# A change to a kernel

A Trainium2 kernel in raw Bass. Each change is traced through the code before it is run; then its result is given, and at the end why.

## The inputs

From the reference program:

~~~python
D_MODEL = 2048
BATCH = 1
SEQ = 256
DEPTH = 1
GRID_W = 64
CTX_LEN = 256
EPS = 1e-6
POOL_GROUPS = 4
POOL_WINDOWS = (2, 4, 8, 16)
POOL_W = D_MODEL // 2
POOL_GC = POOL_W // POOL_GROUPS
POOL_OUT = D_MODEL // POOL_GROUPS
FOUR_GROUPS = 4
FOUR_W = D_MODEL // 2
FOUR_GC = FOUR_W // FOUR_GROUPS
D_SSD = D_MODEL
HEAD_DIM = 64
SSD_HEADS = D_SSD // HEAD_DIM
SSD_GROUPS = 4
HEADS_PER_GROUP = SSD_HEADS // SSD_GROUPS
D_STATE = 128
CONV_W = 5
CHUNK = 128
D_FF = ((8 * D_MODEL // 3 + 255) // 256) * 256
XBC = D_SSD + 2 * SSD_GROUPS * D_STATE
SSD_IN = XBC + 2 * SSD_HEADS
Z_OFF = SSD_IN
POOL_OFF = Z_OFF + D_SSD
FOUR_OFF = POOL_OFF + POOL_W
GATE_OFF = FOUR_OFF + FOUR_W
N_IN = GATE_OFF + 3 * D_MODEL
HG_HEADS = 8
HG_DK = 128
HG_DV = 128
HG_WIDTH = HG_HEADS * HG_DV
HG_CHUNK = 32
ATT_HEADS = 8
ATT_KV_HEADS = 2
HEAD_DIM_2 = 128
ATT_WIDTH = ATT_HEADS * HEAD_DIM_2
WINDOW = 128
ATT_BLOCK = 128
ROPE_THETA = 10000.0
D_MIX = HG_WIDTH + ATT_WIDTH
N_MOD = 6
def setup_inputs(seed=0):
    out = dict(first_inputs(seed))
    for name, value in second_inputs(seed + 1).items():
        if name != "x":
            out[name + "_2"] = value
    return out
def setup_inputs(seed=0):
    import zlib
    import numpy as np
    out = dict(_drawn_inputs(seed))
    spreads = {}
    factors = {'ctx': 5.317,
     'c_ctx': 5.081,
     'b_ada': 4.435,
     'norm_mix_w': 3.353,
     'norm_ffn_w': 3.632,
     'conv_b': 24.079,
     'd_skip': 200.0,
     'ssd_norm_w': 6.153,
     'pool_scale': 6.631,
     'ctx_2': 4.243,
     'b_mod_2': 5.572,
     'norm_mix_g_2': 6.013,
     'norm_ffn_g_2': 3.948,
     'hg_norm_g_2': 7.739,
     'q_norm_g_2': 8.0,
     'k_norm_g_2': 8.0,
     'attn_sink_2': 8.0}
    for name, (base, spread) in spreads.items():
        noise = np.random.default_rng([zlib.crc32(name.encode()), seed]).standard_normal(out[name].shape)
        drawn = base * np.exp(spread * noise) if base else spread * noise
        out[name] = __import__('jax').numpy.asarray(drawn.astype(out[name].dtype))
    for name, factor in factors.items():
        out[name] = (out[name] * factor).astype(out[name].dtype)
    return out
~~~

## The kernel

This version passes the check below. Parts that the changes do not touch are left out, as marked.

~~~python
from contextlib import ExitStack
import concourse.bass as bass
from concourse import mybir
ALU = mybir.AluOpType
ACT = mybir.ActivationFunctionType
AX = mybir.AxisListType
F32 = mybir.dt.float32
F32R = mybir.dt.float32r
P = 128
D = 2048
KT = D // P
T = 256
# ... lines 13 to 19 left out
NEG = -1e30
WAYS = 4
# ... lines 22 to 24 left out
for _n, _w in [("b_ada", 96), ("norm_mix_w", 16), ("norm_ffn_w", 16), ("conv_w", 120), ("conv_b", 24),
               ("d_skip", 32), ("ssd_norm_w", 16), ("pool_scale", 16), ("final_norm_w", 16), ("c", 16),
               ("c_ctx", 16), ("c_2", 16), ("c_ctx_2", 16), ("b_mod_2", 96), ("norm_mix_g_2", 16),
               ("norm_ffn_g_2", 16), ("hg_lb_2", 32), ("hg_norm_g_2", 1), ("q_norm_g_2", 1),
               ("k_norm_g_2", 1), ("attn_sink_2", 8), ("a_log", 1), ("dt_bias", 1)]:
    _small(_n, _w)
NSMALL = sum(w for _, w in SMALL.values())
QT = KT // 4
# ... lines 33 to 39 stand in the diff
class Tile:
    def __init__(self, kind, idx, n, total, ring, bank=None):
        self.kind, self.idx, self.n, self.total, self.ring, self.last, self.bank = kind, idx, n, total, ring, None, bank
class Plan:
    def __init__(self):
        self.beats, self.pieces, self.tiles = [], [], {}
        self.jobs, self.posts, self.turns = [], [], False
        self.pace, self.flow = [2.0, 5.0], [0.0, 0.0]
        self.back, self.modded = iter(()), set()
        self.lins, self.aux = "lin3", "aux_b"
    def add(self, *beat):
        self.beats.append(beat)
    def step(self):
        while self.jobs:
            if next(self.jobs[0], "end") != "end":
                if self.turns:
                    self.jobs.append(self.jobs.pop(0))
                return True
            self.jobs.pop(0)
        return False
# ... lines 60 to 65 left out
        for _ in self.back:
            pass
    def need(self, layer, j):
        while (layer, j) not in self.modded:
            assert next(self.back, "end") != "end" or (layer, j) in self.modded
# ... lines 71 to 86 left out
    def lin(self, kind, idx, srcs, n, width=P, ntok=1):
        t = self.tiles[kind, idx] = Tile(kind, idx, n, sum(WIDTH[s[0]] // width for s in srcs), self.lins)
        g, cost = 0, n * ntok if ntok > 1 else n
        for s in srcs:
            for p, w in self.cut(*s):
                self.add("use", p)
                a = 0
                for k in range(w // width):
                    g += 1
                    before = len(self.beats)
                    mark = len(self.beats)
                    self.flowed(cost, g)
                    if len(self.beats) > before or k == w // width - 1:
                        self.beats.insert(mark, ("mm", t, p, a, k + 1, g - (k + 1 - a), k == w // width - 1))
                        a = k + 1
                t.last = p
        self.add("ev_" + kind, t)
        return t
# ... lines 105 to 125 left out
def segments(s, n, *beat):
    for _ in range(n):
        s.add(*beat)
        yield
# ... lines 130 to 178 left out
def schedule():
# ... lines 180 to 197 left out
        for _ in range(2):
# ... lines 199 to 209 left out
        s.posts.append((5, lambda g=g: s.add("silu", 16 + g)))
        s.posts.append((14, lambda g=g: s.add("btok", g)))
        conv(20 + g)
        s.posts.append((3, lambda g=g: s.add("silu", 20 + g)))
# ... lines 214 to 240 left out
    s.pace[1] = 4.7
# ... lines 242 to 244 left out
        (p, _), = s.cut("w_pool", n)
# ... lines 246 to 289 left out
        s.pace[0] = 6.5
# ... lines 291 to 296 left out
    s.pace[0] = 1.2
    def values(p, first, n):
        s.lin("val", (p, first, n), [("w_in2_i", p, i) for i in range(2)], T, T, n)
    def gates(h, d):
        s.lin("fg", (h, d), [("w_in2_s", 8 + 8 * d + h)], 512)
    values(0, 0, 2)
    s.finish()
    s.add("norm2", 0)
    for i in (1, 4, 7):
        s.posts.append((i, lambda: s.add("norm2", 0)))
# ... lines 307 to 313 stand in the diff
    def hgrn(h):
# ... lines 315 to 320 stand in the diff
            if h + d:
                gates(h, d)
            if h < 4:
                s.add("x3", 2 * h + d)
        while h and done[h - 1] < 3:
            s.step()
# ... lines 327 to 378 stand in the diff
    s.aux = "aux_2"
    s.add("end", 8)
    for m in range(16):
        s.lin("res", ("out2b", m), [("w_out_2", m, 1)], T)
    s.drain()
    s.add("end", 7)
# ... lines 385 to 390 left out
class Marks:
    def __init__(self):
        self.sems, self.count, self.table, self.last, self.dry = {}, {}, {}, {}, True
    def up(self, name, *key, n=1):
        self.count[name] = self.count.get(name, 0) + n
        self.table[(name, *key)] = self.count[name]
        self.last[self.engine] = name, self.count[name]
        return self.sems[name], n
    def at(self, name, *key):
        if name == "fence":
            return [x for n, v in self.table[("fence", *key)].values() for x in (self.sems[n], v)] if not self.dry else []
        if self.dry:
            return self.sems[name], 0
        return self.sems[name], self.table[(name, *key)]
    def fence(self, i):
# ... lines 406 to 412 left out
class Buf:
    def __init__(self, t, sem=None, after=None):
        self.t, self.sem, self.holder, self.after = t, sem, None, after
class Slots:
    def __init__(self, marks):
        self.where, self.before, self.left, self.marks = {}, {}, {}, marks
    def claim(self, buf, *key):
        if key not in self.where:
            self.where[key], self.before[key] = buf, buf.holder
            buf.holder = key
        return self.where[key].t
    def take(self, ring, *key):
        if key not in self.where:
            ring.append(ring.pop(0))
            self.claim(ring[-1], *key)
        return self.where[key].t
    def buf(self, *key):
        return Blank() if self.marks.dry and key not in self.where else self.where[key].t
    def sem(self, *key):
        return "raw0" if self.marks.dry and key not in self.where else self.where[key].sem
    def free(self, *key, by):
        self.left[key] = by if isinstance(by, list) else [by]
    def freed(self, *key):
        held = self.before[key]
        marks = self.left.get(held) if held else ([self.where[key].after] if self.where[key].after else [])
        if self.marks.dry:
            return []
        return [x for m in marks for x in self.marks.at(*m)]
# ... lines 441 to 443 left out
    def wait_ge(self, *pairs):
        for sem, value in zip(pairs[::2], pairs[1::2]):
            if value > self.seen.get(id(sem), 0):
                self.e.wait_ge(sem, value)
                self.seen[id(sem)] = value
# ... lines 449 to 472 left out
def program(nc, A, out, ctx):
    def sb(name, n, dt=F32, stack=ctx):
        return stack.enter_context(nc.sbuf_tensor(name, [P, n], dt))
    M = Marks()
    for name in SEMS:
        M.sems[name] = ctx.enter_context(nc.semaphore(f"s_{name}"))
    up, at = M.up, M.at
    S = Slots(M)
# ... lines 481 to 485 left out
    ident, ones, triF, triB, rotm = (cst[:, i * P:(i + 1) * P] for i in range(5))
# ... lines 487 to 492 left out
    e_eps = misc[:, 0:1]
# ... lines 494 to 505 left out
    def carve(n, dt=F32):
        names[0] += 1
        return sb(f"t{names[0]}", n, dt, scopes[-1])[:, :]
    def carve3(k, n, dt=F32):
        return carve(k * n, dt).rearrange("p (k n) -> p k n", k=k)
    def pair(k, n):
        return [carve3(k, n, F32R) for _ in range(2)]
    def ring(n, make, after=None):
        return [Buf(make(), None, after) for _ in range(n)]
# ... lines 515 to 556 left out
    gt = ring(4, lambda: carve(T), f2)
# ... lines 558 to 564 left out
    f3, f4, f5, f6, f7 = (("fence", i) for i in range(3, 8))
# ... lines 566 to 571 left out
    F = [ffn_memory(f3), None]
    mod_memory((0, 5), f3, 2, 2)
    mod_rings[1, 0], accs[1, 0] = mod_rings[0, 5], accs[0, 5]
    c2sq = ring(1, lambda: carve(PIECE), f3)
    c2tmp = [Buf(c2sq[0].t[:, i * T:(i + 1) * T], None, ("norm_a", "c2")) for i in range(2)]
    c2rs = carve(T)
    rs3 = mod_rings[0, 5][0].t[:, 0:T]
# ... lines 579 to 595 stand in the diff
    wtm = carve(2 * P).rearrange("p (a n) -> p a n", a=2)
    sqh = wtm.rearrange("p a n -> p (a n)")
    Sd = [carve(P) for _ in range(2)]
# ... lines 599 to 614 stand in the diff
    scope()
    F[1] = ffn_memory(f7)
    mod_memory((1, 5), f7, 2, 1)
    leave()
    leave()
    ffn_tmp = [[Buf(b.t, None, after) for b in F[i]["tp"]] for i, after in ((0, f3), (1, f7))]
    for i in range(2):
# ... lines 622 to 628 stand in the diff
    streams = ((cin, rstd0[:, 0:T], CTX), (xR, rstd0[:, T:2 * T], LAT))
    plan = schedule()
    pieces, beats = plan.pieces, ahead(plan)
    def sm(name, i=0, n=None):
        o, w = SMALL[name]
        return small[:, o + i:o + i + (w - i if n is None else n)]
# ... lines 635 to 638 left out
    def done(t):
        return at("used", t.last)
# ... lines 641 to 648 left out
    def sp(e):
        g = Seen(e)
        M.engine = "sp"
        e.dma_start(small[:, :], A["small"]).then_inc(*up("small_in", n=16))
        e.dma_start(cst[:, :], A["consts"]).then_inc(*up("cst_in", n=16))
        def ada(c, k):
# ... lines 655 to 657 left out
            e.dma_start(b, A["w_ada_s"][c, k]).then_inc(*up(S.sem("ada", c, k), "ada", c, k, n=16))
        def stage(p):
            name, idx, lo_, hi_ = pieces[p]
            src = A[name]
            for i in idx:
                src = src[i]
            b = S.take(raws, "raw", p)
            S.free("raw", p, by=("lo", p))
            g.wait_ge(*S.freed("raw", p))
            e.dma_start(b[:, 0:hi_ - lo_], src[:, lo_:hi_]).then_inc(*up(S.sem("raw", p), "raw", p, n=16))
        def store():
# ... lines 669 to 671 left out
            e.wait_ge(M.sems["stored"], 64)
        run(beats, {"ada": ada, "stage": stage, "store": store})
    def pool(e):
        g = Seen(e)
        M.engine = "pool"
# ... lines 677 to 699 left out
        def hg_in():
            g.wait_ge(*at(*f5))
            for d in range(2):
                e.memset(cumc[d][:, T - d * T:T - d * T + 1], 0.0)
                e.memset(cuml[d][:, d * T:d * T + 1], 0.0)
            for d in range(2):
                ins = e.memset(KE[d], 0.0)
            ins.then_inc(*up("zero"))
        run(beats, {"mod": mod, "pf_load": pf_load, "ctx2": ctx2, "hg_in": hg_in})
    def pe(e):
        g = Seen(e)
        M.engine = "pe"
        def mm(o, l, r, start=True, stop=True):
            return e.matmul(o, l, r, start=start, stop=stop)
        def rms_sum(bank, sq, name, i, n, of=16):
# ... lines 715 to 744 left out
        def rms_in(v):
            for i in range(KT):
# ... lines 747 to 751 left out
                sq = S.buf("sq", f"in{v}", i // 4)
# ... lines 753 to 770 left out
        def inputs(t, k):
# ... lines 772 to 779 left out
            if t.kind in ("hq", "aq", "fg"):
                return at("norm_v", "n2h", k if t.kind == "fg" else 15)
            if t.kind == "val":
                return at("norm_v", "n2h", k) if t.idx[1] + t.idx[2] > 2 else at("norm_v", "c2h", 15)
            if t.kind == "res" and t.idx[1] == 0:
                stage = t.idx[0]
# ... lines 786 to 792 stand in the diff
            return []
        def product(t, p, a, b, g0, last):
            if t.kind in ("tok", "val", "vtok"):
                return by_tokens(t, p, a, b, g0, last)
# ... lines 797 to 859 left out
        def turn(ps, src, n, idn=ident):
# ... lines 861 to 900 left out
        def ssd(gr):
# ... lines 902 to 945 left out
            for h in range(8):
                S.claim(pb, "decay", gr, h)
                g.wait_ge(*S.freed("decay", gr, h), *at("dt_v", "acsT"), *at("init_v", "identR"))
                for d in range(2):
                    rs, o = d * 32 + 8 * gr + h, pb.t[:, d * T:(d + 1) * T]
# ... lines 951 to 1027 left out
        def hgrn(h):
# ... lines 1029 to 1040 left out
            g.wait_ge(*S.freed("S", h), *at("hg_a", "ktk", h), *at("val_a", h // 2, 0))
# ... lines 1042 to 1047 left out
            for d in range(2):
                S.take(rings["aux_c"], "sc", h, d)
                g.wait_ge(*S.freed("sc", h, d), *at("hg_a", "KE", h, d, 7), *at("hg_v", "Ql", h, d))
                p_ = S.buf("sc", h, d)
# ... lines 1052 to 1059 stand in the diff
            ps = S.buf("o", h)[:, 0:T]
            g.wait_ge(*S.freed("o", h), *at("hg_v", "W2", h), *at("hg_v", "Qi", h, 1), *at("val_a", h // 2, 1))
            for i in range(2):
                mm(ps, S.buf("vt", h // 2)[:, 2 + i, hc], W2[:, i, :], i == 0, False)
            mm(ps, Sd[0], Qi[0], False, False)
            mm(ps, Sd[1], Qi[1], False, True).then_inc(*up("hg_pe", "o", h))
            yield
# ... lines 1067 to 1098 stand in the diff
            for i in range(2):
                S.take(rings["aux_c"], "pT", h, i)
                ps = S.buf("pT", h, i)
                g.wait_ge(*S.freed("pT", h, i), *at("at_v", "p", h, i))
                turn(lambda c: ps[:, c * P:(c + 1) * P], lambda c: way_sc[w][:, i, c * P:(c + 1) * P], 4).then_inc(*up("at_pe", "pT", h, i))
# ... lines 1104 to 1106 left out
            g.wait_ge(*S.freed("ao", h), *at("at_a", "pT", h, 1), *at("val_a", "v", 1))
            for c in range(4):
                v = S.buf("ev", "v", c // 2)[:, c % 2 * T + kv * P:c % 2 * T + (kv + 1) * P]
                ins = mm(ps, v, way_pT[w][:, c, :], c == 0, c == 3)
# ... lines 1111 to 1117 stand in the diff
        fn = e.activation
        def square(ring, name, i, x, n, scale=1.0):
            S.take(ring, "sq", name, i)
            g.wait_ge(*S.freed("sq", name, i))
            fn(S.buf("sq", name, i)[:, 0:n], x, ACT.Square, scale=scale).then_inc(*up("sq_a", name, i))
        def root(name, o, n, width, end=15):
            g.wait_ge(*at("rms_pe", name, end), *at("init_v", "eps"))
            fn(o, S.buf("rms", name)[:, 0:n], ACT.Sqrt, scale=1.0 / width, bias=e_eps).then_inc(*up("norm_a", name))
        g.wait_ge(*at("small_in"))
        for v, name in enumerate(("c", "c_ctx", "c_2", "c_ctx_2")):
            fn(csil[:, v, :], sm(name), ACT.Silu).then_inc(*up("silu_a", v))
        e.dma_start(xR, A["xT"]).then_inc(*up("x_in", n=16))
        e.dma_start(cin, A["ctxT"]).then_inc(*up("ctx_in", n=16))
        def rms_in(v):
            x, rs, _ = streams[v]
            g.wait_ge(*at("x_in" if v else "ctx_in"))
            for i in range(4):
                S.take(sqs0, "sq", f"in{v}", i)
                g.wait_ge(*S.freed("sq", f"in{v}", i))
                sq = S.buf("sq", f"in{v}", i).rearrange("p (k n) -> p k n", k=4)
                fn(sq, x[:, 4 * i:4 * i + 4, :], ACT.Square).then_inc(*up("sq_a", f"in{v}", i))
            g.wait_ge(*at("rms_pe", f"in{v}", 3), *at("init_v", "eps"))
            fn(rs, S.buf("rms", f"in{v}")[:, 0:T], ACT.Sqrt, scale=1.0 / D, bias=e_eps).then_inc(*up("norm_a", f"in{v}"))
        def ada_sum(c):
            g.wait_ge(*at("ada_sum", c), *(at("ada_pe", "tr", c - 2) if c > 1 else ()))
            fn(rows[c % 2][0:2, :], banks[3 + c % 2].t[0:2, :], ACT.Copy).then_inc(*up("start_a", "row", c))
        def ada_h(c):
            for v, (x, _, cols) in enumerate(streams):
                g.wait_ge(*at("start_v", "n", v), *at("start_v", "a", c, 1 - v))
                for k in range(2 * c, 2 * c + 2):
                    fn(x[:, k, :], x[:, k, :], ACT.Identity, scale=avec[:, 1 - v, k:k + 1], bias=mv[:, 0, 6 - 6 * v, k:k + 1]).then_inc(
                        *up("start_a", "x", v, k))
            for v, (x, _, cols) in enumerate(streams):
                q = slice(2 * c, 2 * c + 2)
                g.wait_ge(*at("start_a", "x", v, 2 * c + 1))
                fn(hT[0][:, q, cols], x[:, q, :], ACT.Copy).then_inc(*up("start_a", "h", v, c))
        def stage(p):
# ... lines 1155 to 1157 left out
            g.wait_ge(*at(S.sem("raw", p), "raw", p), *S.freed("split", p))
            fn(S.buf("split", p)[0][:, 0:n], S.buf("raw", p)[:, 0:n], ACT.Copy).then_inc(*up("hi", p))
        def silu(m):
# ... lines 1161 to 1163 left out
            fn(CT[:, m - 20:m - 19, :] if m >= 20 else c, c, ACT.Silu, bias=sm("conv_b", m, 1)).then_inc(*up("conv_a", m))
# ... lines 1165 to 1202 left out
        def ssd(gr):
# ... lines 1204 to 1210 left out
            for h in range(8):
# ... lines 1212 to 1215 left out
                for d in range(2):
                    for q in range(2):
                        c, rs = slice(d * T + q * P, d * T + (q + 1) * P), d * 32 + 8 * gr + h
# ... lines 1219 to 1242 left out
        def ev_tok(t):
            dst = pvl if t.idx < 2 else fv
# ... lines 1245 to 1326 left out
        def ev_val(t):
# ... lines 1328 to 1330 left out
            for i in range(n // 2):
                a = first + 2 * i
                g.wait_ge(*done(t), *S.freed("vt", p))
                fn(S.buf("vt", p)[:, a:a + 2, :], S.buf("ps", t, i).rearrange("p (q n) -> p q n", q=2), ACT.Copy).then_inc(*up("val_a", p, a // 2))
                S.free("ps", t, i, by=("val_a", p, a // 2))
        def hg_lb():
            g.wait_ge(*at("hg_v", "lb_d"))
            fn(lbv, lbv, ACT.Exp).then_inc(*up("hg_a", "lb"))
        def ev_fg(t):
# ... lines 1340 to 1342 left out
            g.wait_ge(*done(t), *S.freed("f", h, d))
            fn(S.buf("f", h, d), S.buf("ps", t), ACT.Sigmoid).then_inc(*up("hg_a", "f", h, d))
            S.free("ps", t, by=("hg_a", "f", h, d))
        def hg_gates(h):
            for d in range(2):
                g.wait_ge(*at("hg_v", "kk", h, d))
                fn(S.buf("f", h, d), S.buf("f", h, d), ACT.Ln).then_inc(*up("hg_a", "ln", h, d))
                fn(kk[d][:, T:512], kk[d][:, T:512], ACT.Ln, scale=-1.0).then_inc(*up("hg_a", "lk", h, d))
        def ev_hq(t):
# ... lines 1352 to 1354 left out
            g.wait_ge(*done(t), *S.freed("q", h))
            fn(S.buf("q", h), S.buf("ps", t)[:, 0:T], ACT.Silu).then_inc(*up("hg_a", "q", h))
            S.free("ps", t, by=("hg_a", "q", h))
        def ev_hgg(t):
# ... lines 1359 to 1361 left out
            g.wait_ge(*done(t), *S.freed("gg", h))
            fn(S.buf("gg", h), S.buf("ps", t)[:, 0:T], ACT.Silu).then_inc(*up("hg_a", "gg", h))
            S.free("ps", t, by=("hg_a", "gg", h))
        def hgrn(h):
            for d in range(2):
                o = 1 if d == 0 else 0
                g.wait_ge(*at("hg_v", "cumc", h, d), *at("zero"))
                if h:
                    g.wait_ge(*at("hg_v", "cat", h - 1))
                fn(ke[d], cumc[d][:, o:o + T], ACT.Exp).then_inc(*up("hg_a", "ke", h, d))
            yield
# ... lines 1373 to 1384 stand in the diff
                if h:
                    g.wait_ge(*at("hg_pe", "o", h - 1))
                fn(Qi[d], c0[:, o:o + T], ACT.Exp).then_inc(*up("hg_a", "Qi", h, d))
            keys_of(0)
            g.wait_ge(*at("hg_pe", "keT", h), *(at("hg_pe", "S", h - 1) if h else ()))
            for d in range(2):
                ins = fn(ktk[d], S.buf("keT", h)[:, 2 * d * P:(2 * d + 2) * P].rearrange("p (i n) -> p i n", i=2), ACT.Copy)
            ins.then_inc(*up("hg_a", "ktk", h))
# ... lines 1393 to 1400 left out
            fn(sqh, S.buf("o", h)[:, 0:T], ACT.Square).then_inc(*up("hg_a", "sq", h))
            yield
            g.wait_ge(*at("hg_pe", "hsq", h), *at("init_v", "eps"))
            fn(rsh, S.buf("hsq", h)[:, 0:T], ACT.Sqrt, scale=1.0 / P, bias=e_eps).then_inc(*up("hg_a", "rs", h))
            S.free("hsq", h, by=("hg_a", "rs", h))
        def ev_kraw(t):
            i = t.idx
            S.take(evf[0], "ev", "kraw", i)
            g.wait_ge(*done(t), *S.freed("ev", "kraw", i))
            fn(S.buf("ev", "kraw", i), S.buf("ps", t), ACT.Copy).then_inc(*up("at_a", "kraw", i))
            S.free("ps", t, by=("at_a", "kraw", i))
        def ev_vtok(t):
            for i in range(2):
                S.take(evf[1], "ev", "v", i)
                g.wait_ge(*done(t), *S.freed("ev", "v", i))
                fn(S.buf("ev", "v", i), S.buf("ps", t, i), ACT.Copy).then_inc(*up("val_a", "v", i))
# ... lines 1417 to 1454 stand in the diff
                b, o = 8 * i, way_st[w]
                sc = way_sc[w][:, i, :]
                g.wait_ge(*at("at_v", "max", h, i))
                fn(sc, sc, ACT.Exp, bias=o[:, b + 1:b + 2], accum_out=o[:, b + 2:b + 3]).then_inc(*up("at_a", "p", h, i))
# ... lines 1459 to 1469 stand in the diff
        run(beats, {"rms_in": rms_in, "ada_sum": ada_sum, "ada_h": ada_h, "stage": stage, "silu": silu, "btok": btok, "xtok": xtok, "ev_dt": ev_dt, "dt": dt, "ssd": ssd, "ev_z": ev_z,
# ... lines 1471 to 1477 stand in the diff
        tt, ts = e.tensor_tensor, e.tensor_scalar
        def stt(o, a, s, b, op0, op1):
            return e.scalar_tensor_tensor(out=o, in0=a, scalar=s, in1=b, op0=op0, op1=op1)
        def scaled(o, sc, layer, norm, after=()):
            g.wait_ge(*at("mod_v", "mv", layer, sc), *at("small_in"))
            return stt(o, mv[:, layer, sc, :], 1.0, sm(norm), ALU.add, ALU.mult)
        e.memset(e_eps, EPS).then_inc(*up("init_v", "eps"))
# ... lines 1485 to 1507 left out
        def norm_in(v):
            x, rs, _ = streams[v]
            g.wait_ge(*at("norm_a", f"in{v}"))
            e.reciprocal(rs, rs).then_inc(*up("start_v", "rs", v))
            g.wait_ge(*at("start_v", "rs", v))
            tt(x, x, rs.unsqueeze(1).to_broadcast([P, KT, T]), ALU.mult).then_inc(*up("start_v", "n", v))
        def ada_tr(c):
# ... lines 1515 to 1522 left out
            for v in range(2):
                stt(avec[:, v, ks], mv[:, 0, 1 + 6 * v, ks], 1.0, sm("norm_mix_w", 2 * c, 2), ALU.add, ALU.mult).then_inc(
# ... lines 1525 to 1556 left out
        def modsum(layer, j, half, _):
            bias = "b_ada" if layer == 0 else "b_mod_2"
# ... lines 1559 to 1842 left out
        def ctx2(_):
# ... lines 1844 to 1850 left out
            def came(k):
# ... lines 1852 to 1877 left out
        def hg_lb():
# ... lines 1879 to 1897 left out
        def hg_gates(h):
# ... lines 1899 to 1918 left out
            for d in range(2):
                lk = kk[d][:, T:512]
                g.wait_ge(*at("hg_v", "cuml", h, d), *at("hg_a", "lk", h, d))
                tt(lk, lk, cuml[d][:, 1 - d:T + 1 - d], ALU.subtract).then_inc(*up("hg_v", "lk", h, d))
        def hgrn(h):
# ... lines 1924 to 1927 left out
            def keys_of(d):
                c0, o = cuml[d], 1 if d == 0 else 0
# ... lines 1930 to 1937 left out
                ts(Ql[d][:, 2, :], c0[:, o:o + T][:, far], c0[:, P:P + 1], None, ALU.subtract).then_inc(*up("hg_v", "dq", h, d))
                g.wait_ge(*at("hg_a", "Ql", h, d))
                tt(Ql[d][:, 0:2, :], Ql[d][:, 0:2, :], S.buf("q", h).rearrange("p (a n) -> p a n", a=2), ALU.mult)
                tt(Ql[d][:, 2, :], Ql[d][:, 2, :], S.buf("q", h)[:, far], ALU.mult).then_inc(*up("hg_v", "Ql", h, d))
                g.wait_ge(*at("hg_a", "Qi", h, d))
# ... lines 1943 to 1956 left out
            g.wait_ge(*at("hg_pe", "sc", h, 0), *(at("hg_pe", "hsq", h - 1) if h else ()))
            tt(W2[:, 0, 0:P], pa[:, 0:P], triF, ALU.mult)
            tt(W2[:, 1, P:T], pa[:, 256:384], triF, ALU.mult)
            e.tensor_copy(W2[:, 0, P:T], pa[:, P:T]).then_inc(*up("hg_v", "sc", h, 0))
            S.free("sc", h, 0, by=("hg_v", "sc", h, 0))
            g.wait_ge(*at("hg_pe", "sc", h, 1))
            e.tensor_copy(W2[:, 1, 0:P], pb_[:, 0:P])
            tt(wtm[:, 0], pb_[:, 256:384], triB, ALU.mult)
            tt(wtm[:, 1], pb_[:, P:T], triB, ALU.mult).then_inc(*up("hg_v", "sc", h, 1))
            S.free("sc", h, 1, by=("hg_v", "sc", h, 1))
            g.wait_ge(*at("hg_v", "sc", h, 1))
# ... lines 1968 to 1971 left out
            g.wait_ge(*at("hg_a", "rs", h))
            e.reciprocal(rsh, rsh).then_inc(*up("hg_v", "rs", h))
            g.wait_ge(*at("hg_v", "rs", h))
            stt(rsh, S.buf("o", h)[:, 0:T], sm("hg_norm_g_2"), rsh, ALU.mult, ALU.mult).then_inc(*up("hg_v", "on", h))
            S.free("o", h, by=("hg_v", "on", h))
            g.wait_ge(*at("hg_v", "on", h), *at("hg_a", "gg", h))
            tt(cat[:, h, :], rsh, S.buf("gg", h), ALU.mult).then_inc(*up("hg_v", "cat", h))
        def at_in():
# ... lines 1980 to 2021 stand in the diff
                g.wait_ge(*at("at_v", "max0", h, i))
                ts(o[:, b + 1:b + 2], o[:, b:b + 1], snk, -1.0, ALU.max, ALU.mult).then_inc(*up("at_v", "max", h, i))
            yield
            for i in range(2):
                b = 8 * i
                g.wait_ge(*at("at_a", "sink", h, i))
                tt(o[:, b + 4:b + 5], o[:, b + 2:b + 3], o[:, b + 3:b + 4], ALU.add).then_inc(*up("at_v", "den", h, i))
                g.wait_ge(*at("at_v", "den", h, i))
                e.reciprocal(o[:, b + 4:b + 5], o[:, b + 4:b + 5]).then_inc(*up("at_v", "inv", h, i))
                g.wait_ge(*at("at_v", "inv", h, i))
                ts(sc[:, i, :], sc[:, i, :], o[:, b + 4:b + 5], None, ALU.mult).then_inc(*up("at_v", "p", h, i))
# ... lines 2033 to 2035 left out
            g.wait_ge(*at("at_pe", "ao", h))
            e.tensor_copy(sc[:, 0, 0:T], S.buf("ao", h)[:, 0:T]).then_inc(*up("at_v", "o", h))
            S.free("ao", h, by=("at_v", "o", h))
            g.wait_ge(*at("at_a", "cat", 8 + h))
            tt(hT[1][:, 8 + h, CTX], sc[:, 0, 0:T], hT[0][:, 8 + h, CTX].bitcast(F32), ALU.subtract).then_inc(*up("at_v", "cat", 8 + h))
        run(beats, {"ada": ada, "norm_in": norm_in, "ada_tr": ada_tr, "ada_h": ada_h, "begin": begin,
# ... lines 2042 to 2048 stand in the diff
        M.count = {}
        if dry:
            for engine in (sp, pool, act, dve, pe):
                engine(Dry())
# ... lines 2053 to 2069 left out
def constants():
# ... lines 2071 to 2086 left out
    def box(n, w):
        k = np.arange(n)
        lo, hi = np.clip(k - w // 2, 0, n), np.clip(k + w - w // 2, 0, n)
        return ((k[None] >= lo[:, None]) & (k[None] < hi[:, None])) / (hi - lo)[:, None]
    pm = np.stack([(np.kron(box(T // 64, w), box(64, w)) - np.eye(T)).T for w in (2, 4, 8, 16)])
    pm = pm.reshape(4, 2, P, T).transpose(2, 0, 1, 3)
    inv = np.float32(10000.0) ** (-np.arange(32, dtype=np.float32) / np.float32(32))
# ... lines 2094 to 2102 stand in the diff
def layout(v):
    import numpy as np
    v = {k: np.asarray(a) for k, a in v.items()}
    o = {}
    tile = lambda a: np.ascontiguousarray(a[0].T.reshape(KT, P, T).transpose(1, 0, 2)).reshape(P, KT * T)
# ... lines 2108 to 2112 left out
    col = lambda a: a.reshape(-1, P).T
# ... lines 2114 to 2163 left out
~~~

## The check

Each version is built for the chip and then run in the instruction-level simulator with its race detector on. The run must end, and the outputs must be finite and agree with the reference within bounds. A version can fail by a data race, a semaphore race, a deadlock, NaN or inf, wrong values, a read of memory that it has not written, or a refusal by the build. The simulator fills memory that was never written with NaN and refuses most reads of bytes that still belong to an earlier tile.

## Change 1, to the kernel above

~~~diff
--- before.py
+++ after.py
@@ -33,7 +33,6 @@
 FIRST = ("dt", 0), ("conv", 16), ("conv", 17), ("conv", 18), ("conv", 19), ("conv", 0)
 FIRST_BANK = 7, 0, 1, 2, 5, 6
 NST = 8
-EARLY = 1, 1, 1, 2, 2, 2, 2, 5
 WIDTH = {"w_first": len(FIRST) * QT * P, "w_in_s": 2048, "w_in_t": 2048, "w_pool": 1024, "w_fourier": 1024, "w_ssd_out": 2048,
          "w_out": 2048, "w_ffn_gu": 2048, "w_ffn_down": 2816, "w_in2_i": 2048, "w_in2_s": 2048, "w_in2_v": 2048,
          "w_out_2": 1024, "w_gu_2": 2048, "w_down_2": 2816}
@@ -307,7 +306,7 @@
     s.posts.append((9, lambda: s.add("end", 5)))
     gates(0, 0)
     s.back = mods(s, 1, [2, 3, 4])
-    s.pace[:] = [3.2, 4.2]
+    s.pace[:] = [2.8, 4.4]
     s.aux = "aux_c"
     s.add("hg_in")
     done = [0] * 8
@@ -315,6 +314,9 @@
         for done[h] in range(1, 9):
             s.add("hgrn", h)
             yield
+            if done[h] in (1, 2, 4, 5):
+                s.add("prep", "q", h)
+                yield
     for h in range(8):
         s.finish(1)
         for d in range(2):
@@ -327,52 +329,35 @@
         s.add("hg_gates", h)
         s.lin("hq", h, [("w_in2_s", h)], T)
         s.lin("hgg", h, [("w_in2_s", 32 + h)], T)
+        s.lin("aq", h, [("w_in2_s", 40 + h)], T)
         if h == 0:
             values(0, 2, 2)
         elif h % 2 and h < 7:
             values((h + 1) // 2, 0, 4)
         s.jobs.append(hgrn(h))
+    s.pace[0] = 2.0
     for i in range(2):
         s.lin("kraw", i, [("w_in2_s", 48 + i)], 512)
+        s.jobs.append(segments(s, 4, "prep", "k", i))
     s.lin("vtok", 0, [("w_in2_v", 0), ("w_in2_v", 1)], T, T, 4)
     s.finish()
     s.add("end", 6)
     s.add("at_in")
-    keyed = set()
-    def keys(i):
-        yield from segments(s, 2, "keys", i)
-        s.add("keys", i)
-        keyed.add(i)
-    busy, raw = {}, []
+    busy = [False] * WAYS
     def attend(h):
-        for n in range(10):
-            while n == 5 and len(keyed) < 2:
-                yield
+        for n in range(6):
             s.add("attend", h)
-            if n == 1:
-                raw.remove(h)
-            if n < 9:
-                yield
-        busy[(h + 2) % WAYS] = False
-    def way_keys(i):
-        busy[i] = True
-        yield from keys(i)
-        busy[i] = False
-    s.jobs.extend([way_keys(0), way_keys(1)])
-    s.turns, s.pace[0] = True, 1.4
+            if n < 5:
+                yield
+        busy[h % WAYS] = False
+    s.need(1, 2)
+    s.turns, s.pace[0] = True, 0.95
     for h in range(8):
-        while len(raw) == 3:
+        while busy[h % WAYS]:
             s.step()
-        raw.append(h)
-        s.lin("aq", h, [("w_in2_s", 40 + h)], T)
-        w = (h + 2) % WAYS
-        while busy.get(w):
-            s.step()
-        busy[w] = True
+        busy[h % WAYS] = True
         s.jobs.append(attend(h))
-        for m in range(sum(EARLY[:h]), sum(EARLY[:h + 1])):
-            if m == 0:
-                s.need(1, 2)
+        for m in (2 * h, 2 * h + 1):
             s.lin("res", ("out2a", m), [("w_out_2", m, 0)], T)
     s.finish()
     s.turns = False
@@ -579,17 +564,20 @@
     leave()
     scope()
     mod_memory((1, 2), f5, 2, 1)
-    cat = carve3(8, T)
+    cat, qp = carve3(8, T), carve3(8, T)
+    ropec, ropes = carve(T), carve(T)
     rs2 = cat[:, 7, :]
     evf = [ring(2, lambda: carve(512), f5) for _ in range(2)]
     scope()
-    KE = [carve3(8, T) for _ in range(2)]
+    KE = [carve3(12, P) for _ in range(2)]
     evq, evg = ring(1, lambda: carve(T), f5), ring(2, lambda: carve(T), f5)
     kk = [carve(512) for _ in range(2)]
     cumc = [carve(T + 1) for _ in range(2)]
     cuml = [carve(T + 1) for _ in range(2)]
     ktk = [carve3(2, P) for _ in range(2)]
-    Ql = [KE[0][:, 5:8, 0:P], KE[1][:, 0:3, P:T]]
+    Ql = [KE[d][:, 9:12, :] for d in range(2)]
+    qt = carve3(2, 512)
+    prepared = Buf(qt, None, f5)
     Qi = [carve(T) for _ in range(2)]
     W2 = carve3(2, T)
     ke = [W2[:, d, :] for d in range(2)]
@@ -599,16 +587,11 @@
     rsh = W2[:, 0, :]
     leave()
     scope()
-    ropec, ropes = carve(T), carve(T)
-    amask = carve3(2, 512)
-    rawq = ring(3, lambda: carve(T), f6)
-    way_sc, way_pT = [], []
-    way_qp, way_st = [], []
-    for _ in range(WAYS):
-        way_sc.append(carve3(2, 512))
-        way_pT.append(carve3(4, T))
-        way_qp.append(carve(T))
-        way_st.append(carve(16))
+    amask = carve3(2, T)
+    way_sc = [carve3(2, 512) for _ in range(WAYS)]
+    way_pT = [carve3(4, T) for _ in range(WAYS)]
+    sq2 = [Buf(way_pT[0][:, i, :], None, ("fence", 8)) for i in range(3)]
+    way_st = [carve(16) for _ in range(WAYS)]
     ways = [Buf(i, None, f6) for i in range(WAYS)]
     leave()
     leave()
@@ -622,7 +605,7 @@
         for n, b in enumerate(F[i]["tp"]):
             b.after = ("norm_v", f"ffn{i}", 12 + n)
     n2_tmp = [Buf(b.t, None, f4) for b in F[0]["tp"]]
-    sq_rings = {"out": gt[0:3], "down01": F[0]["sq"], "n2": F[0]["sq"], "out2b": [Buf(b.t, None, ("fence", 8)) for b in rawq]}
+    sq_rings = {"out": gt[0:3], "down01": F[0]["sq"], "n2": F[0]["sq"], "out2b": sq2}
     acc_bufs = {st: [Buf(a, None, f) for a in accs[st]] for st, f in (((0, 2), f2), ((0, 5), f3), ((1, 2), f5), ((1, 5), f7))}
     acc_bufs[1, 0] = acc_bufs[0, 5]
     CTX, LAT, ALL = slice(0, T), slice(T, 512), slice(0, 512)
@@ -786,7 +769,7 @@
                 if stage == "out":
                     return at("merge_v", "split", k)
                 if stage == "out2a":
-                    return at("at_v", "cat", 7)
+                    return at("at_v", "cat", k)
                 if stage == "out2b":
                     return at("at_v", "cat", 8 + k)
                 return at("ffn_v", "hid", int(stage[4]), int(stage[5]) * HF + k)
@@ -1052,8 +1035,8 @@
                 for j in range(8):
                     a = j // 4
                     col = 32 * j if a == d else 256 + 32 * (j % 4)
-                    mm(p_[:, col:col + 32], KE[d][:, j, a * P:(a + 1) * P], Ql[d][:, a, 32 * (j % 4):32 * (j % 4) + 32])
-                ins = mm(p_[:, P - d * P:T - d * P], KE[d][:, 4 - d, d * P:(d + 1) * P], Ql[d][:, 2, :])
+                    mm(p_[:, col:col + 32], KE[d][:, j + a, :], Ql[d][:, a, 32 * (j % 4):32 * (j % 4) + 32])
+                ins = mm(p_[:, P - d * P:T - d * P], KE[d][:, 4, :], Ql[d][:, 2, :])
                 ins.then_inc(*up("hg_pe", "sc", h, d))
             yield
             S.take(rings["aux_c"], "o", h)
@@ -1067,32 +1050,23 @@
             S.take(rings["aux_c"], "hsq", h)
             g.wait_ge(*S.freed("hsq", h), *at("hg_a", "sq", h))
             mm(S.buf("hsq", h)[:, 0:T], ones, sqh).then_inc(*up("hg_pe", "hsq", h))
-        def head_sum(key, w, n):
+        def prep(what, i):
+            key, n = (what, i), T if what == "q" else 512
+            yield
             S.take(rings["aux_c"], "hn", *key)
             g.wait_ge(*S.freed("hn", *key), *at("at_a", "sq", *key))
-            mm(S.buf("hn", *key)[:, 0:n], ones, way_sc[w][:, 0, 0:n]).then_inc(*up("at_pe", "hn", *key))
-        def rotate(key, src):
+            mm(S.buf("hn", *key)[:, 0:n], ones, qt[:, 0, 0:n]).then_inc(*up("at_pe", "hn", *key))
+            yield
+            yield
             S.take(rings["aux_c"], "rot", *key)
             g.wait_ge(*S.freed("rot", *key), *at("at_v", "hn", *key))
-            mm(S.buf("rot", *key)[:, 0:T], rotm, src).then_inc(*up("at_pe", "rot", *key))
-        def keys(i):
-            yield
-            head_sum(("k", i), i, 512)
-            yield
-            rotate(("k", i), S.buf("ev", "kraw", i)[:, T:512])
+            mm(S.buf("rot", *key)[:, 0:T], rotm, qp[:, i, :] if what == "q" else S.buf("ev", "kraw", i)[:, T:512]).then_inc(*up("at_pe", "rot", *key))
         def attend(h):
-            w, kv = (h + 2) % WAYS, h // 4
-            yield
-            head_sum(("q", h), w, T)
-            yield
-            yield
-            rotate(("q", h), way_pT[w][:, 0, :])
-            yield
-            yield
+            w, kv = h % WAYS, h // 4
             for i in range(2):
                 S.take(rings["aux_c"], "s", h, i)
-                g.wait_ge(*S.freed("s", h, i), *at("at_v", "rope", "q", h), *at("at_v", "rope", "k", 0), *at("at_v", "rope", "k", 1))
-                mm(S.buf("s", h, i), way_qp[w][:, i * P:(i + 1) * P], S.buf("ev", "kraw", kv)).then_inc(*up("at_pe", "s", h, i))
+                g.wait_ge(*S.freed("s", h, i), *at("at_v", "rope", "q", h), *at("at_v", "rope", "k", kv))
+                mm(S.buf("s", h, i), qp[:, h, i * P:(i + 1) * P], S.buf("ev", "kraw", kv)).then_inc(*up("at_pe", "s", h, i))
             yield
             yield
             yield
@@ -1111,7 +1085,7 @@
             ins.then_inc(*up("at_pe", "ao", h))
         run(beats, {"ada": ada, "ada_sum": ada_sum, "ada_tr": ada_tr, "rms_in": rms_in, "mm": product, "pool": pooled, "modsum": modsum, "btok": btok, "xtok": xtok, "dt": dt, "ssd": ssd,
                     "pool_fourier": pool_fourier, "ev_res": ev_res, "ctx2": ctx2, "norm2": norm2, "hgrn": hgrn,
-                    "keys": keys, "attend": attend, "end": M.fence})
+                    "prep": prep, "attend": attend, "end": M.fence})
     def act(e):
         g = Seen(e)
         M.engine = "act"
@@ -1373,12 +1347,14 @@
             def keys_of(d):
                 c0, lk = cuml[d], kk[d][:, T:512]
                 g.wait_ge(*at("hg_v", "lk", h, d), *at("zero"), *(at("hg_pe", "sc", h - 1, 1) if h else ()))
+                flat_ = KE[d].rearrange("p j n -> p (j n)")
                 for j in range(8):
                     if d == 0:
-                        n, bi = slice(P if j > 4 else 0, 32 * (j + 1)), c0[:, 32 * j:32 * j + 1]
+                        a, b, bi = P if j > 4 else 0, 32 * (j + 1), c0[:, 32 * j:32 * j + 1]
                     else:
-                        n, bi = slice(32 * j, P if j < 3 else T), c0[:, 32 * (j + 1):32 * (j + 1) + 1]
-                    fn(KE[d][:, j, n], lk[:, n], ACT.Exp, bias=bi).then_inc(*up("hg_a", "KE", h, d, j))
+                        a, b, bi = 32 * j, P if j < 3 else T, c0[:, 32 * (j + 1):32 * (j + 1) + 1]
+                    o = P * j if (j < 4 or d == 0 and j == 4) else P * j
+                    fn(flat_[:, o + a:o + b], lk[:, a:b], ACT.Exp, bias=bi).then_inc(*up("hg_a", "KE", h, d, j))
                 g.wait_ge(*at("hg_v", "dq", h, d))
                 fn(Ql[d], Ql[d], ACT.Exp).then_inc(*up("hg_a", "Ql", h, d))
                 o = 1 if d == 0 else 0
@@ -1417,38 +1393,31 @@
                 S.free("ps", t, i, by=("val_a", "v", i))
         def at_in():
             g.wait_ge(*at(*f6))
-            e.dma_start(ropec, A["ropec"]).then_inc(*up("rc_in", n=16))
-            e.dma_start(ropes, A["ropes"]).then_inc(*up("rs_in", n=16))
             e.dma_start(amask.rearrange("p t n -> p (t n)"), A["amask"]).then_inc(*up("am_in", n=16))
             for h in range(8):
                 g.wait_ge(*at("hg_v", "cat", h), *done_of("vtok", 0))
                 fn(hT[0][:, h, CTX], cat[:, h, :], ACT.Copy).then_inc(*up("at_a", "cat", h))
+        def hg_in():
+            g.wait_ge(*at(*f4))
+            e.dma_start(ropec, A["ropec"]).then_inc(*up("rc_in", n=16))
+            e.dma_start(ropes, A["ropes"]).then_inc(*up("rs_in", n=16))
         def ev_aq(t):
             h = t.idx
-            S.take(rawq, "rawq", h)
-            S.free("rawq", h, by=("at_v", "hn", "q", h))
-            g.wait_ge(*done(t), *S.freed("rawq", h))
-            fn(S.buf("rawq", h), S.buf("ps", t)[:, 0:T], ACT.Copy).then_inc(*up("at_a", "q", h))
+            g.wait_ge(*done(t), *at(*f4))
+            fn(qp[:, h, :], S.buf("ps", t)[:, 0:T], ACT.Copy).then_inc(*up("at_a", "q", h))
             S.free("ps", t, by=("at_a", "q", h))
-        def head(key, w, src, came, n):
-            S.claim(ways[w], "way", *key)
-            S.free("way", *key, by=("at_v", "rope", *key) if key[0] == "k" else ("at_v", "cat", 8 + key[1]))
-            g.wait_ge(*came, *S.freed("way", *key))
-            fn(way_sc[w][:, 0, 0:n], src, ACT.Square).then_inc(*up("at_a", "sq", *key))
+        def prep(what, i):
+            key, n = (what, i), T if what == "q" else 512
+            S.claim(prepared, "way", *key)
+            S.free("way", *key, by=("at_v", "rope", *key))
+            g.wait_ge(*at("at_a", "q" if what == "q" else "kraw", i), *S.freed("way", *key))
+            fn(qt[:, 0, 0:n], qp[:, i, :] if what == "q" else S.buf("ev", "kraw", i), ACT.Square).then_inc(*up("at_a", "sq", *key))
             yield
             g.wait_ge(*at("at_pe", "hn", *key), *at("init_v", "eps"))
-            fn(way_sc[w][:, 1, 0:n], S.buf("hn", *key)[:, 0:n], ACT.Sqrt, scale=1.0 / P, bias=e_eps).then_inc(*up("at_a", "rs", *key))
+            fn(qt[:, 1, 0:n], S.buf("hn", *key)[:, 0:n], ACT.Sqrt, scale=1.0 / P, bias=e_eps).then_inc(*up("at_a", "rs", *key))
             S.free("hn", *key, by=("at_a", "rs", *key))
-        def keys(i):
-            yield from head(("k", i), i, S.buf("ev", "kraw", i), at("at_a", "kraw", i), 512)
-            yield
-            yield
         def attend(h):
-            w = (h + 2) % WAYS
-            yield from head(("q", h), w, S.buf("rawq", h), at("at_a", "q", h), T)
-            yield
-            yield
-            yield
+            w = h % WAYS
             yield
             snk = sm("attn_sink_2", h, 1)
             for i in range(2):
@@ -1459,11 +1428,11 @@
                 fn(o[:, b + 3:b + 4], snk, ACT.Exp, bias=o[:, b + 1:b + 2]).then_inc(*up("at_a", "sink", h, i))
             yield
             yield
-            yield
             for i in range(2):
                 g.wait_ge(*at("at_pe", "pT", h, i))
                 fn(way_pT[w][:, :, i * P:(i + 1) * P], S.buf("pT", h, i).rearrange("p (c n) -> p c n", c=4), ACT.Copy).then_inc(*up("at_a", "pT", h, i))
                 S.free("pT", h, i, by=("at_a", "pT", h, i))
+            yield
             yield
             g.wait_ge(*at("at_v", "o", h), *done_of("vtok", 0))
             fn(hT[0][:, 8 + h, CTX], way_sc[w][:, 0, 0:T], ACT.Copy).then_inc(*up("at_a", "cat", 8 + h))
@@ -1471,7 +1440,7 @@
                     "ev_tok": ev_tok, "pool_fourier": pool_fourier, "ev_gate": ev_gate, "ev_res": ev_res, "ffn_in": ffn_in,
                     "ev_gate_f": ev_gate_f, "ev_up_f": ev_up_f, "ctx2": ctx2, "norm2": norm2, "ev_val": ev_val, "hg_lb": hg_lb,
                     "ev_fg": ev_fg, "hg_gates": hg_gates, "ev_hq": ev_hq, "ev_hgg": ev_hgg, "hgrn": hgrn, "ev_kraw": ev_kraw,
-                    "ev_vtok": ev_vtok, "at_in": at_in, "ev_aq": ev_aq, "keys": keys, "attend": attend, "end": M.fence})
+                    "ev_vtok": ev_vtok, "at_in": at_in, "hg_in": hg_in, "ev_aq": ev_aq, "prep": prep, "attend": attend, "end": M.fence})
     def dve(e):
         g = Seen(e)
         M.engine = "dve"
@@ -1980,42 +1949,38 @@
             for h in range(8):
                 g.wait_ge(*at("at_a", "cat", h))
                 tt(hT[1][:, h, CTX], cat[:, h, :], hT[0][:, h, CTX].bitcast(F32), ALU.subtract).then_inc(*up("at_v", "cat", h))
-        def head(key, w, src, gname, dst, n):
-            rs4 = way_sc[w][:, 1, 0:n]
+        def prep(what, i):
+            key, n = (what, i), T if what == "q" else 512
+            x, rs = qp[:, i, :] if what == "q" else S.buf("ev", "kraw", i), qt[:, 1, 0:n]
+            yield
+            yield
             g.wait_ge(*at("at_a", "rs", *key))
-            e.reciprocal(rs4, rs4).then_inc(*up("at_v", "rs", *key))
+            e.reciprocal(rs, rs).then_inc(*up("at_v", "rs", *key))
             g.wait_ge(*at("at_v", "rs", *key))
-            stt(dst, src, sm(gname), rs4, ALU.mult, ALU.mult).then_inc(*up("at_v", "hn", *key))
-        def rope(key, w, src, dst):
-            a, b = way_pT[w][:, 1, :], way_pT[w][:, 2, :]
+            stt(x, x, sm("q_norm_g_2" if what == "q" else "k_norm_g_2"), rs, ALU.mult, ALU.mult).then_inc(*up("at_v", "hn", *key))
+            yield
+            x = x if what == "q" else x[:, T:512]
+            a, b = (qt[:, v, 0:T] for v in range(2))
             g.wait_ge(*at("at_v", "hn", *key), *at("rc_in"), *at("rs_in"))
-            tt(a, src, ropec, ALU.mult).then_inc(*up("at_v", "ra", *key))
+            tt(a, x, ropec, ALU.mult).then_inc(*up("at_v", "ra", *key))
             g.wait_ge(*at("at_pe", "rot", *key))
             tt(b, S.buf("rot", *key)[:, 0:T], ropes, ALU.mult).then_inc(*up("at_v", "rb", *key))
             S.free("rot", *key, by=("at_v", "rb", *key))
             g.wait_ge(*at("at_v", "rb", *key))
-            tt(dst, a, b, ALU.add).then_inc(*up("at_v", "rope", *key))
-        def keys(i):
-            kT = S.buf("ev", "kraw", i)
-            yield
-            head(("k", i), i, kT, "k_norm_g_2", kT, 512)
-            yield
-            rope(("k", i), i, kT[:, T:512], kT[:, T:512])
+            tt(x, a, b, ALU.add).then_inc(*up("at_v", "rope", *key))
         def attend(h):
-            w = (h + 2) % WAYS
-            o, sc, qn = way_st[w], way_sc[w], way_pT[w][:, 0, :]
-            yield
-            head(("q", h), w, S.buf("rawq", h), "q_norm_g_2", qn, T)
-            yield
-            yield
-            rope(("q", h), w, qn, way_qp[w])
-            yield
-            yield
+            w = h % WAYS
+            o, sc = way_st[w], way_sc[w]
+            S.claim(ways[w], "way", h)
+            S.free("way", h, by=("at_v", "cat", 8 + h))
+            yield
+            g.wait_ge(*S.freed("way", h))
             snk = sm("attn_sink_2", h, 1)
             for i in range(2):
                 b = 8 * i
                 g.wait_ge(*at("at_pe", "s", h, i), *at("am_in"))
-                stt(sc[:, i, :], S.buf("s", h, i), P ** -0.5, amask[:, i, :], ALU.mult, ALU.add).then_inc(*up("at_v", "s", h, i))
+                ts(sc[:, i, CTX], S.buf("s", h, i)[:, CTX], P ** -0.5, None, ALU.mult)
+                stt(sc[:, i, LAT], S.buf("s", h, i)[:, LAT], P ** -0.5, amask[:, i, :], ALU.mult, ALU.add).then_inc(*up("at_v", "s", h, i))
                 S.free("s", h, i, by=("at_v", "s", h, i))
                 g.wait_ge(*at("at_v", "s", h, i))
                 e.tensor_reduce(o[:, b:b + 1], sc[:, i, :], AX.X, ALU.max).then_inc(*up("at_v", "max0", h, i))
@@ -2042,7 +2007,7 @@
                     "stage": stage, "mod": mod, "modsum": modsum, "ev_dt": ev_dt, "dt": dt, "ev_conv": ev_conv, "ssd": ssd,
                     "pool_fourier": pool_fourier, "pool": pooled, "ev_four": lambda t: gated(t, 1), "ev_ssdout": lambda t: gated(t, 2),
                     "merge": merge, "ev_res": ev_res, "ffn_in": ffn_in, "ev_up_f": ev_up_f, "ctx2": ctx2, "norm2": norm2, "x3": x3,
-                    "hg_lb": hg_lb, "hg_gates": hg_gates, "hgrn": hgrn, "at_in": at_in, "keys": keys, "attend": attend,
+                    "hg_lb": hg_lb, "hg_gates": hg_gates, "hgrn": hgrn, "at_in": at_in, "prep": prep, "attend": attend,
                     "end": M.fence})
     for dry in (True, False):
         M.dry = dry
@@ -2094,9 +2059,9 @@
     d = np.arange(P)
     pos = np.where((d < 64)[:, None], (n // 64)[None], (n % 64)[None]).astype(np.float32)
     a = pos * inv[d % 32][:, None]
-    mask = np.zeros((2, P, 512), np.float32)
+    mask = np.zeros((2, P, T), np.float32)
     for q in range(2):
-        mask[q, :, T:] = np.where(np.abs(n[None] - (q * P + i)[:, None]) <= 128, 0, NEG)
+        mask[q] = np.where(np.abs(n[None] - (q * P + i)[:, None]) <= 128, 0, NEG)
     f = lambda x: np.ascontiguousarray(x.reshape(P, -1), dtype=np.float32)
     return {"consts": f(c), "dft1": f(d1), "dft2": f(d2), "poolm": f(pm), "ropec": f(np.cos(a)), "ropes": f(np.sin(a)),
             "amask": f(mask.transpose(1, 0, 2))}
~~~

### Trace

1. Hunks in order.
   - `EARLY` is removed.
   - The pace becomes 2.8/4.4.
   - `hgrn(h)` jobs add "prep","q",h after segments 1, 2, 4 and 5. The `aq` product moves into the hgrn loop.
   - `kraw` gets four "prep" beats, and `attend` shrinks to 6 beats on four ways.
   - `qp`, `ropec` and `ropes` move to the outer scope, `KE` becomes 12 blocks of 128, `Ql` becomes blocks 9 to 11, and `qt` is new.
   - `rawq` and `way_qp` are gone, `amask` is halved, and `sq2` lies on `way_pT[0]`.
   - The `out2a` wait becomes per k.
   - The PE, ACT and DVE bodies of prep and attend change, ACT gains `hg_in`, and the mask is shaped 2 x P x T.

2. Does the space grow? The outer scope gains 8 KiB (`qp`) plus 2 KiB (rope).
   - Old attention scope: 2 + 4 + 3 + 4·(4+4+1) + 0.25 = 45.25 KiB.
   - New hgrn scope: KE 12, evq/evg 3, kk 4, cumc and cuml 4.02, ktk 2, qt 4, Qi 2, W2 2, wtm 1, Sd 1 = 35.02 KiB, plus 10 = 45.02.
   - New attention scope: 2 + 32 + 0.25 + 10 = 44.25.

   The peak of this branch does not rise.

3. `KE` for d=0, flat range `o + a : o + b` with o = 128j.
   - j=0 gives 0:32, and j=3 gives 384:512.
   - j=4 gives 512:672, which is block 4 in full and columns 0:32 of block 5.
   - j=5 gives 768:832 (block 6), and j=7 gives 1024:1152 (block 8).

   PE reads `KE[d][:, j + a, :]`: j=4 reads block 5, j=5 block 6, j=7 block 8. The far product reads block 4. All match.

4. `KE` for d=1.
   - j=0 gives 0:128, and j=2 gives 320:384.
   - j=3 gives 480:640, the tail of block 3 and all of block 4.
   - j=4 gives 640:768 (block 5), j=5 gives 800:896 (block 6), and j=7 gives 1120:1152 (block 8).

   The far product used old row 3, second half, which is now block 4. The unwritten columns hold the zeros of `e.memset(KE[d], 0.0)`, and no j writes another j's zero columns. The odd-looking `o = P * j if ... else P * j` has equal arms and does no harm.

5. Does the memset race with `Ql`? It covers blocks 9 to 11. `Ql` lay inside `KE` before too, so the memset had to be ordered ahead of it already. The first DVE write of `Ql` is in lines left out. ACT waits on "zero". The layout gives no new kind of overlap.

6. ACT `hg_in` and `ev_aq` wait for `f4`, yet this scope replaces the F[0] scope, whose other new buffers carry `f5`. Can the rope DMA land while norm2 still uses F[0]'s temporaries?
   - In the schedule `gates(0, 0)` comes before `s.add("hg_in")`, so ACT runs `ev_fg` for (0,0) first.
   - It waits for `S.freed("f", 0, 0)`. The `take` line is left out, but the 512-wide buffers of this scope with a ring are `evf`, made with `f5`, and with no earlier holder `freed` returns `after`.
   - ACT therefore passes fence 5 before it issues the DMAs, and before the first `qp` write.

   The guard is weak as written, but the preceding beat covers it. This remains the riskiest place.

7. Prep for q, h=0, by beat.
   - Beat 1: ACT squares `qp` into `qt[:, 0]` after `at_a q` and `freed way`.
   - Beat 2: PE sums after `at_a sq`, and ACT takes the root after `at_pe hn`.
   - Beat 3: DVE takes the reciprocal, then scales in place into `qp`.
   - Beat 4: PE rotates after `at_v hn`. DVE writes a into `qt[:, 0]`, b into `qt[:, 1]` after `rot`, and then x.

   The write of a follows PE's read of the square through hn, rs and hn. The write of b follows the wait on `at_v hn`, so `rs` has been read. The in-place x is written after `at_pe rot`, so PE has read it. `ropec` and `ropes` are waited for by "rc_in" and "rs_in".

8. Is `qt` shared safely? `hgrn` jobs run one after another while `turns` is False, and the k preps are appended behind them. Each claim of `prepared` waits for the previous `at_v rope`. The first takes `f5`. `s.finish()` empties the jobs before `end 6`, so attention memory starts after the last `qt` use.

9. Beats against yields. ACT prep has one yield for four beats, so its generator ends at beat 2. The `run` body is left out. `Plan.step` uses `next(..., "end")`, and a DVE generator such as old `keys` already ended on its last beat, so an ended generator is tolerated there at least once. Whether a later beat would restart it is not printed. Nothing shown makes it do so.

10. Attend for h=0 with w=0.
    - PE beat 1 computes the scores. DVE beat 2 scales and masks, and ACT beat 2 takes exp after `at_v max`.
    - DVE beat 3 writes p. PE and ACT beat 4 handle pT. PE ao comes later, and DVE and ACT finish at beat 6.
    - h=4 reuses w=0. DVE waits for `("at_v", "cat", 8)`, which follows the ACT copy and its own read of sc. `way_pT` was read before ao.
    - For h=0 DVE waits for `f6`, and ACT's first touch of the way follows `at_v max`.

    These are ordered.

11. Scores: `ts(sc[:, i, CTX], ...)` carries no increment. The following stt on the same DVE queue does, and the reduction waits for it. The two write disjoint columns. The halved mask equals the old columns T:512, and the old first half was zero. Each instruction reads one PSUM tensor, which is legal. `amask` is 2·256 per partition, the same as the DMA.

12. Could the PSUM ring `aux_c` deadlock? Prep adds `hn` after hgrn segment 2 and `rot` after 5, each freed by the next reader. A cycle would need `rot` to wait for a bank of `sc` whose DVE release stands after the rope beat. The ring's length is left out. In attention `s` is freed at DVE beat 2, `pT` at ACT beat 4 and `ao` by `at_v o` before the ACT cat. Only a two-bank ring would tie these up. This stays a residual risk.

13. `out2a` waits on `at_v cat k`. Its m=0 product visits every k, and later m follow on PE. The DVE loop raises cat 0..7 in order. The cat copies overwrite `hT` CTX columns after `done_of("vtok", 0)`, and `aq` now precedes vtok on PE.

14. `sq2` sits on `way_pT[0]` behind fence 8, which the schedule adds after the attention jobs finish. F[1] waits for `f7`, after out2b.

15. Weighing. No printed line yields a certain fault. The riskiest new access is the rope DMA and `qp` write behind only `f4`. It is closed by `g.wait_ge(*done(t), *S.freed("f", h, d))` on the same queue beforehand. Lesser doubts are the ring length and `run`'s handling of ended generators. The forecast is that the version passes.

Verdict before the run: it passes the check (chance of passing: 77 in 100).

### Result

The version passed the check.

## Why change 1 passed

A near version deadlocked:

~~~text
DeadlockException: Deadlock detected!
simulate(): machine quiescent with 47 timeline(s) still parked — deadlock:
  core 0 I-1521: parked on SemWait { wait: SyncWait { sync_type: semaphore, id: 128, ant_name: Some("s_lo"), wait_mode: sem_ge_imm, wait_value: Some(672), wait_reg: None }, receive_overhead_ns: 0 }
  core 0 I-20452: parked on SemWait { wait: SyncWait { sync_type: semaphore, id: 170, ant_name: Some("s_at_a"), wait_mode: sem_ge_imm, wait_value: Some(26), wait_reg: None }, receive_overhead_ns: 29 }
~~~

From that version to this one:

~~~diff
--- before.py
+++ after.py
@@ -336,5 +336,5 @@
             values((h + 1) // 2, 0, 4)
         s.jobs.append(hgrn(h))
-    s.turns = True
+    s.pace[0] = 2.0
     for i in range(2):
         s.lin("kraw", i, [("w_in2_s", 48 + i)], 512)
@@ -352,5 +352,5 @@
         busy[h % WAYS] = False
     s.need(1, 2)
-    s.pace[0] = 0.95
+    s.turns, s.pace[0] = True, 0.95
     for h in range(8):
         while busy[h % WAYS]:
~~~

The single scratch `qt` could most easily have broken. Every prep claims it through `prepared`, and ACT's first beat waits on `S.freed("way", *key)`, the previous key's `("at_v", "rope", *key)`. That rope needs ACT's own second beat, which raises `at_a` "rs". By the code, preps must therefore reach ACT whole, one after another.

`Plan.step` gives that order while `self.turns` is False: the head job keeps its place until it ends. This version sets `s.turns, s.pace[0] = True, 0.95` only after `s.finish()`, when the hgrn and prep jobs are gone. `attend` does not touch `qt`; each way is guarded by `busy`.

The near version set `s.turns = True` before the `kraw` products. `self.jobs.append(self.jobs.pop(0))` then rotated the remaining hgrn job and the two `"prep", "k"` jobs. A second prep's square could stand on ACT ahead of stage and hgrn beats that come before the first prep's rope: ACT waits for a rope, DVE for that later work of ACT, and that work lies behind ACT's wait. The message shows a wait parked on `s_at_a` at 26, which fits, and one on `s_lo` at 672, likely the weight pipeline stalling behind it. It names no engine or key, so which two preps collided is not shown. The pace edit alone was not run.

On a chip. No chip run of this version is shown, and a pass in the simulator leaves that open.

The trace in hindsight. The forecast was right. Step 8 decided it: jobs run "one after another while `turns` is False", and `s.finish()` empties them before attention. It did not say that interleaved preps would make ACT wait on its own later beat.

Step 9's "so an ended generator is tolerated there at least once" holds only for the beat on which the generator ends, and does not carry to a later one. Old DVE `keys` had three beats and two yields, so no beat followed its end; new ACT `prep` has four beats and one yield. `run` is left out, and the pass settles this doubt in the simulator.

Steps 6 and 15 rest on the unprinted `take` in `ev_fg`. Step 12's "Only a two-bank ring" is a guess; the pass settles the ring doubt. The space sums and `KE` ranges recount correctly.

To carry over. When jobs share one scratch buffer whose release depends on a later beat of the engine that waits for it, check that the scheduler cannot interleave those jobs, and where round-robin is switched on relative to the drain.
